# Modulated retention-and-convolution mixer followed by a product-key expert layer

A Trainium2 kernel in raw Bass, and a series of changes to it. Each change is traced through the code, then its result is given.

The mixer stage streams weight blocks through a ring of `NSLOT` slots, projects them on the tensor engine into a ring of three PSUM bank pairs, and runs retention heads and a three-tap convolution on the vector, scalar and GpSimd engines. The expert stage scores keys for five token tiles, picks the top entries, scatters or builds gate values, and multiplies them with activations that were kept in DRAM. Groups of four activations and gates return through `coefficients` into the slots of `aa` and `gt`. The last 72 tokens are handled by gathers into `ag` and `vg` and are transposed back through PSUM banks 0 and 1. Inside a stage, hand-overs between engines and reuses of a slot or PSUM bank are ordered by explicit semaphore counts.

## The inputs

The reference program's inputs, by name, type and shape:

~~~text
x_prompt: float32 [1, 512, 1024]
x_sample: float32 [8, 1, 1024]
c_prompt: float32 [1, 1024]
c_sample: float32 [8, 1024]
state_ret: float32 [1, 8, 4, 128, 128]
cache_conv: float32 [1, 8, 2, 512]
w_ada: float32 [1, 1024, 6144]
b_ada: float32 [1, 6144]
g_pre1: float32 [1, 1024]
g_post1: float32 [1, 1024]
g_pre2: float32 [1, 1024]
g_post2: float32 [1, 1024]
w_in: float32 [1, 1024, 3584]
w_out: float32 [1, 1024, 1024]
conv_w: float32 [1, 3, 512]
conv_b: float32 [1, 512]
w_q: float32 [1, 1024, 2048]
sub_keys: float32 [1, 8, 2, 128, 128]
u_tab: float32 [1, 16384, 1024]
v_tab: float32 [1, 16384, 1024]
~~~

## The kernel

This version passes the check below. Parts that the changes do not touch are left out, as marked.

~~~python
from contextlib import ExitStack
import numpy as np
import concourse.bass as bass
from concourse import mybir
F32 = mybir.dt.float32
F32R = mybir.dt.float32r
U32 = mybir.dt.uint32
ALU = mybir.AluOpType
ACT = mybir.ActivationFunctionType
AX = mybir.AxisListType
P = 128
D = 1024
KD = D // P
SEQ = 512
NS = 8
T = SEQ + NS
TH = T // 2
RH = 4
CHUNKS = SEQ // P
CK = 3
PAST = 4096
EPS = 1e-6
WC = 256
WB = WC // P
NSLOT = 3
PH = 8
NK = 128
TOPK = 16
HK = PH * TOPK
TT = 112
TILES = -(-T // TT)
ND = (TILES - 1) * TT
TG = T - ND
CH = TT // 4
NCH = ND // CH
GB = 4
NGRP = NK // GB
AHEAD = NK
SCATTERED = 2
CLEARS = 16
LOWEST = -3.0e38
ADA, WIN, WOUT, WQ = "ada", "in", "out", "q"
ADA_AT = [part * KD // WB for part in (0, 2, 5, 6)]
# ... lines 44 to 52 left out
def build(nc, xT, cT, w_ada, b_ada, gains, w_in, w_out, w_q, keysT, utab, vtab, s0, conv_s, conv_w,
# ... lines 54 to 56 left out
    with outer:
        def sb(stack, name, shape, dt=F32, side="left"):
            return stack.enter_context(nc.sbuf_tensor(name, shape, dt, side=side))
        def sem(name):
            return outer.enter_context(nc.semaphore(name))
# ... lines 62 to 70 left out
        ps = outer.enter_context(nc.psum_tensor("ps", [P, 8, 512], F32))
        def pair(n):
            return ps[:, 2 * n:2 * n + 2, 0:TH]
        def halves(ap):
            return ap.rearrange("p (a b) -> p a b", a=2)
        def residual(note, await_step, m, slot, x_ok):
            rs_of_samples = rs[:, SEQ:T].unsqueeze(1).to_broadcast([P, KD, NS])
            await_step(note(nc.vector.tensor_tensor(tsm[:], m[:, :, SEQ:T], rs_of_samples, ALU.mult)))
            await_step(note(nc.vector.tensor_tensor(tsm[:], tsm[:], co[:, slot, :, 1:1 + NS], ALU.mult)))
            nc.vector.tensor_tensor(x[:, :, SEQ:T], x[:, :, SEQ:T], tsm[:], ALU.add)
            scaled = []
# ... lines 82 to 103 left out
def mixer_stage(nc, sem, sb, pair, halves, residual, on_chip, hh, hl, qp, io, w_dram):
# ... lines 105 to 107 left out
    with stack:
# ... lines 109 to 194 left out
        RING = 3
        SUMS = 3
        def read_of(m):
            for start, s in ((Q2, qp_ok), (M0, m_ok), (B0, conv_ok), (X0, u_ok), (C0, cg_ok), (G0, g_ok),
                             (Q0, rot_mul)):
                if m >= start:
                    return s, m - start + 1
        ROWS_1, ROWS_2, ROWS_3 = ADA_AT[1:]
        SPLIT_ROWS = ROWS_1 + 2 * RH
# ... lines 204 to 219 left out
        N_IN, V_AT = 14, 4
        IN_AT = ROWS_1
        HEADS_AT = IN_AT + N_IN
        OUT_AT = HEADS_AT + 2 * RH
        Q_AT = OUT_AT + D // WC
        MIXED = 1 + KD
        SECOND = MIXED + RH
        ADA_BANKS = (((0, 1), 2, 0), ((7,), 7, WC), ((0,), 2, 0))
        def ada_part(n):
            return 0 if n < ROWS_1 else 1 if n < ROWS_2 else 2
        with nc.Block() as block:
            @block.sync
            def _(sp):
                sp.dma_start(cs[:], io["cT"]).then_inc(in_c, 16)
                def load(n):
                    kind, at = order[n]
                    if n >= NSLOT:
                        last = n - NSLOT
                        if last in split:
                            sp.wait_ge(wl_ok, split.index(last) + 1)
                        else:
                            sp.wait_ge(mod_mm, rows_at[last] + 1)
                    sp.dma_start(wr[:, n % NSLOT], w_dram[kind][at]).then_inc(w_slot[n % NSLOT], 16)
                load(0)
                sp.dma_start(x[:], io["xT"]).then_inc(in_x, 16)
                sp.dma_start(cst[:], io["consts"]).then_inc(in_cst, 16)
                for n in range(1, NSLOT):
                    load(n)
                for dst, name in ((bad[:], "b_ada"), (gain[:], "gains"), (cw[:], "conv_w"),
                                  (exs[:, :, 0:CK - 1, :], "conv_s"), (kde[:], "kdecay")):
                    sp.dma_start(dst, io[name]).then_inc(in_misc, 16)
                for n in range(NSLOT, len(order)):
                    load(n)
                    c = n - ROWS_1 - 7
                    if c == 0:
                        sp.wait_ge(blank_ok, 1)
                    if 0 <= c < CLEARS:
                        size = NGRP * 2 * SCATTERED // CLEARS
                        i, g = divmod(c * size, NGRP)
                        wide = TT // CH // 2
                        sp.dma_start(io["gates"][g:g + size, :, i * wide:(i + 1) * wide]
                                     .rearrange("g p c a t -> p g (c a t)"),
                                     blank[:].unsqueeze(1).to_broadcast([P, size, TT * GB // 2])).then_inc(io["cleared"], 16)
                    if n == ROWS_1 + 2:
                        sp.dma_start(tg[:], io["trig"]).then_inc(in_trig, 16)
                    if n == ROWS_1 + 6:
                        for hd in range(2):
                            sp.dma_start(dec[:, hd, :], io["decay"][hd]).then_inc(in_dec[hd], 16)
                        sp.dma_start(state, io["s0"]).then_inc(in_state, 16)
                    if n == ROWS_1 + 14:
                        sp.wait_ge(rot_mul, 2 * RH)
                        sp.dma_start(sel, io["starts"]).then_inc(in_sel, 16)
# ... lines 272 to 277 left out
                def weights():
                    n = done[0]
                    done[0] += 1
                    pe.wait_ge(w_slot[n % NSLOT], 16 * (n // NSLOT + 1))
                    return n % NSLOT
                def parts():
                    done[0] += 1
                    i = halved[0]
                    halved[0] += 1
                    pe.wait_ge(wl_ok, i + 1)
                    return i % 2
# ... lines 289 to 320 left out
                def ada_step(first=False):
                    if not first:
                        ada_turn()
                    ada_product()
                def norm_sums(k, ready, count):
                    pe.wait_ge(ready, count)
                    for a in range(2):
                        last = nc.tensor.matmul(pair(SUMS)[:, a, :], ones, mix[:, k, a * TH:(a + 1) * TH],
                                                start=(k == 0), stop=(k == KD - 1))
                    if k == KD - 1:
                        last.then_inc(ss_mm, 1)
# ... lines 332 to 352 left out
                def all_read():
                    for m in range(max(0, made[0] - RING), made[0]):
                        pe.wait_ge(*read_of(m))
# ... lines 356 to 448 left out
                def behind(b):
                    if b:
                        norm_sums(b - 1, m_ok, b)
# ... lines 452 to 467 left out
            def _(act):
# ... lines 469 to 478 left out
                def high(i):
                    n = split[i]
                    act.wait_ge(w_slot[n % NSLOT], 16 * (n // NSLOT + 1))
                    if i >= 2:
                        act.wait_ge(*used[i - 2])
                    nc.scalar.activation(wh[:, i % 2], wr[:, n % NSLOT], ACT.Copy).then_inc(wh_ok, 1)
                def root(n):
                    act.wait_ge(ms_ok, n)
                    nc.scalar.activation(rs[:], rs[:], ACT.Sqrt).then_inc(rt_ok, 1)
                def high_h(n, shift):
                    base = (n - 1) * (1 + KD)
                    act.wait_ge(hk_ok, base + 1)
                    nc.scalar.activation(hh[:, :, SEQ:T], tsm[:], ACT.Copy).then_inc(hh_ok, 1)
                    for k in range(KD):
                        act.wait_ge(hk_ok, base + k + 2)
                        nc.scalar.activation(hh[:, k, 0:SEQ], h[:, k, 0:SEQ], ACT.Identity,
                                             bias=mod[:, shift * KD + k, 0:1]).then_inc(hh_ok, 1)
                act.wait_ge(in_c, 16)
                nc.scalar.activation(cs[:], cs[:], ACT.Silu).then_inc(silu_c, 1)
                act.wait_ge(silu_c, 1)
                nc.scalar.activation(cp[:, :, 0:1 + NS], cs[:], ACT.Copy).then_inc(chi_ok, 1)
                high(0)
                act.wait_ge(in_x, 16)
                nc.scalar.activation(mix[:], x[:], ACT.Square).then_inc(sq_ok, 1)
                for i in range(1, ROWS_1):
                    high(i)
# ... lines 505 to 510 left out
                for i in range(N_IN):
                    if i + 1 < N_IN:
                        high(IN_AT + i + 1)
                    if i == V_AT + 1:
                        act.wait_ge(v_mm, 2)
                        nc.scalar.activation(vt[:], ps[:, 0:CHUNKS, :], ACT.Copy).then_inc(v_ok, 1)
                        nc.scalar.activation(vs[:], ps[:, CHUNKS, :], ACT.Copy).then_inc(v_ok, 1)
                    if V_AT + 2 <= i < V_AT + 4:
                        if i == V_AT + 2:
# ... lines 520 to 530 left out
                act.wait_ge(conv_ok, RH)
                nc.scalar.activation(hh[:, RH:KD], mix[:, RH:KD], ACT.Copy).then_inc(hc_ok, 1)
                high(HEADS_AT + 1)
                act.wait_ge(in_misc, 16 * 5)
                for hd in range(RH):
# ... lines 536 to 538 left out
                    for c in range(CHUNKS):
                        nc.scalar.activation(kd[:, c, :], ps[:, 4, c * P:(c + 1) * P], ACT.Copy,
                                             scale=kde[:, hd, c:c + 1]).then_inc(kd_ok, 1)
                    copy_rows(1)
                    if hd < RH - 1:
                        high(HEADS_AT + 2 * hd + 2)
                    act.wait_ge(o_mm, hd + 1)
                    nc.scalar.activation(qk[:, 1, hd, 0:SEQ], ps[:, 5, :], ACT.Copy).then_inc(o_ok, 1)
                    act.wait_ge(st_mm, hd + 1)
                    nc.scalar.activation(so[:, hd, :], ps[:, 6, 0:P], ACT.Copy).then_inc(st_ok, 1)
                    copy_rows(1)
                    if hd < RH - 1:
# ... lines 551 to 553 left out
                nc.scalar.activation(qk[:, 1, :, SEQ:T], ps[:, 2, 0:RH * NS].rearrange("p (h b) -> p h b", h=RH),
                                     ACT.Copy).then_inc(o_ok, 1)
                def high_rows(hd):
                    act.wait_ge(ret_ok, hd + 1)
                    nc.scalar.activation(hh[:, hd], mix[:, hd], ACT.Copy).then_inc(hh_ok, 1)
                for hd in range(RH):
                    if hd:
                        high_rows(hd - 1)
                    act.wait_ge(oc_ok, hd + 1)
                    if hd:
                        act.wait_ge(va_mm, hd)
                    nc.scalar.activation(t1, qk[:, 1, hd, :], ACT.Square).then_inc(oq_ok, 1)
                    act.wait_ge(ve_ok, hd + 1)
                    nc.scalar.activation(t2, t2, ACT.Sqrt).then_inc(sd_ok, 1)
                    if hd < RH - 1:
                        copy_rows(1)
# ... lines 570 to 573 left out
                for b in range(KD):
# ... lines 575 to 577 left out
                    nc.scalar.activation(halves(scr[:, b, :]), pair((M0 + b) % RING), ACT.Copy)
                    nc.scalar.activation(halves(mix[:, b, :]), pair((M0 + b) % RING), ACT.Square).then_inc(m_ok, 1)
                root(2)
                copy_rows(2)
                for k in range(KD):
                    act.wait_ge(x1_ok, k + 1)
                    nc.scalar.activation(mix[:, k], x[:, k], ACT.Square).then_inc(sq_ok, 1)
                    if k == 3:
                        copy_rows(1)
# ... lines 587 to 590 left out
                for b in range(2 * PH):
                    if b % WB == 0 and Q_AT + b // WB + 1 < len(split):
                        high(Q_AT + b // WB + 1)
                    act.wait_ge(proj_mm, Q2 + b + 1)
                    nc.scalar.activation(halves(qp[:, b, :]), pair((Q2 + b) % RING), ACT.Copy).then_inc(qp_ok, 1)
                act.wait_ge(qp_ok, 2 * PH)
            @block.gpsimd
            def _(pool):
                nc.gpsimd.memset(ext[:, :, 0:CK - 1], 0.0).then_inc(zero_ok, 1)
                nc.gpsimd.memset(blank[:], 0.0).then_inc(blank_ok, 1)
                for n in range(2 * RH):
                    pool.wait_ge(rot_mul, n + 1)
                    nc.gpsimd.tensor_tensor(qk[:, n // RH, n % RH, :], mix[:, n % 2, :], mix[:, 2 + n % 2, :],
                                            ALU.add).then_inc(rot_ok, 1)
                pool.wait_ge(in_state, 16)
                for hd in range(RH):
                    nc.gpsimd.tensor_scalar(state[:, :, hd, :], state[:, :, hd, :], 1.0 - 2.0 ** (-5 - hd),
                                            None, ALU.mult).then_inc(s0_ok, 1)
                pool.wait_ge(u_ok, RH)
                pool.wait_ge(in_misc, 16 * 5)
                pool.dma_start(io["conv_p"], ext[:, :, SEQ:SEQ + CK - 1]).then_inc(stored, 16)
                pool.dma_start(io["conv_so"], exs[:, :, 1:CK, :]).then_inc(stored, 16)
                pool.wait_ge(hc_ok, 1)
                nc.gpsimd.tensor_tensor(hl[:, RH:KD], mix[:, RH:KD], hh[:, RH:KD].bitcast(F32), ALU.subtract)\
                    .then_inc(hd_ok, 1)
                for hd in range(2, RH):
                    pool.wait_ge(pr_ok, CHUNKS * (hd - 1))
                    pool.dma_start(dec[:, hd % 2, :], io["decay"][hd]).then_inc(in_dec[hd], 16)
                pool.wait_ge(st_ok, RH)
                pool.dma_start(io["ret_p"], so[:]).then_inc(stored, 16)
                pool.wait_ge(sn_ok, NS)
                pool.dma_start(io["ret_s"], state).then_inc(stored, 16)
                pool.wait_ge(stored, 16 * 4)
            @block.vector
            def _(dve):
                done = [0]
                def note(ins):
                    done[0] += 1
                    ins.then_inc(steps, 1)
                    return done[0]
                def await_step(n):
                    dve.wait_ge(steps, n)
                def link(ins):
                    await_step(note(ins))
                def low(i):
                    dve.wait_ge(wh_ok, i + 1)
                    nc.vector.tensor_tensor(wl[:, i % 2], wr[:, split[i] % NSLOT], wh[:, i % 2].bitcast(F32),
                                            ALU.subtract).then_inc(wl_ok, 1)
                def coefficients(slot, part, g):
                    m = mod[:, part * KD:(part + 1) * KD, :]
                    gb = gain[:, g, :].unsqueeze(2).to_broadcast([P, KD, 1 + NS])
                    if part % 3 == 1:
                        link(nc.vector.scalar_tensor_tensor(co[:, slot], m, 1.0, gb, ALU.add, ALU.mult))
                    else:
                        link(nc.vector.tensor_tensor(co[:, slot], m, gb, ALU.mult))
# ... lines 646 to 654 left out
                def inverse_rms(n):
                    dve.wait_ge(ss_mm, n)
                    nc.vector.tensor_scalar(halves(rs[:]), pair(SUMS), 1.0 / D, EPS, ALU.mult, ALU.add)\
                        .then_inc(ms_ok, 1)
                    dve.wait_ge(rt_ok, n)
                    link(nc.vector.reciprocal(rs[:], rs[:]))
                def modulated(n, slot, shift, first_high):
# ... lines 662 to 666 left out
                    for k in range(KD + 2):
                        if k < KD:
                            nc.vector.scalar_tensor_tensor(h[:, k, 0:SEQ], x[:, k, 0:SEQ], co[:, slot, k, 0:1],
                                                           rs[:, 0:SEQ], ALU.mult, ALU.mult).then_inc(hk_ok, 1)
                        if k == 1:
                            dve.wait_ge(hh_ok, first_high + 1)
# ... lines 673 to 696 left out
                for i in range(N_IN):
# ... lines 698 to 713 left out
                    if V_AT + 6 <= i < V_AT + 8:
                        dve.wait_ge(zero_ok, 1)
                        for b in range(WB * (i - V_AT - 6), WB * (i - V_AT - 5)):
                            n = X0 + b
                            dve.wait_ge(proj_mm, n + 1)
                            dve.wait_ge(cg_ok, b + 1)
                            c, xv = mix[:, RH + b, :], pair(n % RING)
                            nc.vector.tensor_tensor(ext[:, b, CK - 1:CK - 1 + TH], xv[:, 0, :], c[:, 0:TH], ALU.mult)
                            nc.vector.tensor_tensor(ext[:, b, CK - 1 + TH:CK - 1 + SEQ], xv[:, 1, 0:SEQ - TH],
                                                    c[:, TH:SEQ], ALU.mult)
                            nc.vector.tensor_tensor(exs[:, b, CK - 1, :], xv[:, 1, SEQ - TH:TH],
                                                    c[:, SEQ:T], ALU.mult).then_inc(u_ok, 1)
                    if i == V_AT + 8:
                        dve.wait_ge(u_ok, RH)
                        for j in range(CK):
                            for b in range(RH):
                                y = mix[:, RH + b, :]
                                for tap, out in ((ext[:, b, j:j + SEQ], y[:, 0:SEQ]), (exs[:, b, j, :], y[:, SEQ:T])):
                                    if j == 0:
                                        last = nc.vector.tensor_scalar(out, tap, cw[:, b, 0:1], cw[:, b, CK:CK + 1],
                                                                       ALU.mult, ALU.add)
                                    else:
                                        last = nc.vector.scalar_tensor_tensor(out, tap, cw[:, b, j:j + 1], out,
                                                                              ALU.mult, ALU.add)
                            link(last)
                    if i >= V_AT + 8:
                        for b in range(WB * (i - V_AT - 8), WB * (i - V_AT - 7)):
                            y = halves(mix[:, RH + b, :])
                            dve.wait_ge(proj_mm, B0 + b + 1)
                            nc.vector.tensor_tensor(y, pair((B0 + b) % RING), y, ALU.mult).then_inc(conv_ok, 1)
                low(HEADS_AT)
                for hd in range(RH):
                    dve.wait_ge(in_dec[hd], 16)
                    if hd:
                        dve.wait_ge(o_mm, hd)
# ... lines 749 to 762 left out
                def low_rows(hd):
                    dve.wait_ge(hh_ok, MIXED + hd + 1)
                    nc.vector.tensor_tensor(hl[:, hd], mix[:, hd], hh[:, hd].bitcast(F32), ALU.subtract)\
                        .then_inc(hl_ok, 1)
# ... lines 767 to 793 left out
                for i in range(1, 2 * PH * P // WC):
                    low(Q_AT + i)
                coefficients(3, 5, 3)
def peer_stage(nc, sem, sb, pair, halves, residual, on_chip, hh, hl, packed, qp, io):
    x, h, mod, cst, gain, co, tsm, rs, ps = on_chip
    ones, ident, iota = cst[:, 0, :], cst[:, 1, :], cst[:, 2, :]
    starts, widths = cst[0:TT, 3, 0:TOPK], cst[0:TT, 3, TOPK:TOPK + 8]
    ROW = [TOPK // (r + 1) for r in range(TOPK)]
    AT = [sum(ROW[:r]) for r in range(TOPK)]
    NC = sum(ROW)
    NW, NH, NA, NV, NL, NG, NE = 3, 3, 2, 2, 3, 4, 2
    LEAD = 2
    NP, FIRST_PAIR = 4, 2
    PARTS = GB
    FIRST_LOW = 3
    A_TILE = 16
    EVERY = 9
    LAST = 2 * NK
    GCH = 16
    G0 = 8
    OH = 4
    SPREAD = TILES - 1 - SCATTERED
    BATCHES = SPREAD * TT // OH
    B0 = 67
    def score_block(i):
        return A_TILE * i
    def exp_block(i):
        return A_TILE * i + 13
    def batches(m):
        return min(BATCHES, max(0, (m - B0) * 5 // 4))
    def batches_of(m):
        return range(batches(m - 1), batches(m))
    def store_at(c):
        last = -(-(c + 1) * CH // OH)
        return next(m for m in range(NK) if batches(m) >= last) + 6
    def summed(n):
        return 0 if n < G0 else min(HK, -(-(n - G0 + 1) * HK // (NK - G0 - 1)))
    stack, early = ExitStack(), ExitStack()
    with stack:
# ... lines 833 to 836 left out
        on_h = h[:].rearrange("p k t -> p (k t)")
        s = on_h[0:TT, 0:2 * PH * NK].rearrange("p (j n) -> p j n", n=NK)
        s2 = on_h[0:TT, 2 * PH * NK:4 * PH * NK].rearrange("p (j n) -> p j n", n=NK)
        gate = sb(stack, "gate", [TT, TILES, HK])
        where = sb(stack, "where", [TT, TILES, HK], U32)
        row = sb(stack, "row", [TT, HK], U32)
        token = sb(stack, "token", [P, 2])
        on_q = qp[:].rearrange("p j t -> p (j t)")
        vg = on_q[0:TG, 0:NG * D].rearrange("p (n d) -> p n d", n=NG)
        aa = on_q[:, NG * D:NG * D + NV * GB * ND].rearrange("p (n a t) -> p n a t", n=NV, a=GB)
        packed.close()
        pairs = sb(stack, "pairs", [P, NP, 2, D], F32, "right")
        def raw(m):
            j, at = divmod(m - NK, 2)
            return us[:, m % NW] if j < FIRST_PAIR else pairs[:, j % NP, at]
        def landed(m):
            j = (m - NK) // 2
            if j < FIRST_PAIR:
                return w_in[m % NW], 16 * (m // NW + 1)
            return v_in[j % NP], 16 * PARTS * ((j - FIRST_PAIR) // NP + 1)
        keys = sb(early, "keys", [P, 2 * PH, NK])
# ... lines 858 to 870 left out
        pick = sb(early, "pick", [TT, 2, HK])
        spread = sb(early, "spread", [TT, SPREAD, 2, HK])
        flat = over
        quarter = start[:].bitcast(U32)
        pt = sb(early, "pt", [P, SPREAD, 3, TT])
        ga, eq = (on_q[:, n * NE * OH * P:(n + 1) * NE * OH * P].rearrange("p (e t n) -> p e t n", e=NE, t=OH)
                  for n in range(2))
        stage = sb(early, "stage", [P, 2, NK, CH])
        early.close()
        gt = sb(stack, "gt", [P, NV, NCH, GB, CH])
        ch = sb(stack, "ch", [P, NL, ND], F32R)
        cl = sb(stack, "cl", [P, NL, ND], F32R)
        fg = sb(stack, "fg", [TG, D])
        ag = sb(stack, "ag", [TG, HK])
        gr = sb(stack, "gr", [TG, 1])
        dr = sb(stack, "dr", [TT, ND // TT])
        acc = h
        squares = qp[:, 0:KD, :]
        gathered_squares = on_q[0:TG, KD * T:KD * T + D]
        TP = SEQ - ND
        ON_POOL = (0, 2, 4)
# ... lines 892 to 917 left out
        cl_ok = sem("cl_ok")
        ag_in = [sem(f"ag_in{n}") for n in range(HK // GCH)]
        vg_in = [sem(f"vg_in{n}") for n in range(NG)]
        fg_ok = sem("fg_ok")
        gms_ok = sem("gms_ok")
        grt_ok = sem("grt_ok")
        fn_ok = sem("fn_ok")
        f_mm = sem("f_mm")
        f_ok = sem("f_ok")
        fs_ok = sem("fs_ok")
        fm_ok = sem("fm_ok")
        fsq_ok = sem("fsq_ok")
        sum_ok = sem("sum_ok")
        ft_mm = sem("ft_mm")
        fss_mm, fms_ok, frt_ok, fr_ok = (sem(n) for n in ("fss_mm", "fms_ok", "frt_ok", "fr_ok"))
        fb_mm = sem("fb_mm")
        t_ok = sem("t_ok")
        y_ok = sem("y_ok")
        yp_ok = sem("yp_ok")
        y_out = sem("y_out")
        def stored(n):
            return a_kept[n % NA], 32 * (n // NA + 1)
        products = io["ahead"].rearrange("n p t -> (n p t)")
        rows_of_a = products.rearrange("(g p t) -> g p t", p=P, t=GB * T)
        with nc.Block() as block:
            @block.sync
            def _(sp):
                def load(m):
                    if m >= NW:
                        sp.wait_ge(ul_ok, m - NW + 1)
                    src = io["utab"][m].rearrange("p k e -> p (k e)") if m < NK else io["vtab"][:, m - NK, :]
                    sp.dma_start(us[:, m % NW], src).then_inc(w_in[m % NW], 16)
                def load_pair(j):
                    if j < FIRST_PAIR + NP:
                        sp.wait_ge(w_mm, NK)
                    else:
                        sp.wait_ge(ul_ok, NK + 2 * (j - NP + 1))
                    for part in range(PARTS):
                        n, at = divmod(part, PARTS // 2)
                        columns = slice(at * 2 * D // PARTS, (at + 1) * 2 * D // PARTS)
                        sp.dma_start(pairs[:, j % NP, n, columns], io["vtab"][:, 2 * j + n, columns])\
                            .then_inc(v_in[j % NP], 16)
                def keep(m):
                    to, at = rows_of_a[m // GB], m % GB
                    sp.wait_ge(a_ok, m + 1)
                    for low, high, base in ((0, ND, 0), (ND, T, GB * ND)):
                        width = high - low
                        sp.dma_start(to[:, base + at * width:base + (at + 1) * width], a[:, m % NA, low:high])\
                            .then_inc(a_kept[m % NA], 16)
                def store(c):
                    sp.wait_ge(g_ok, -(-(c + 1) * CH // OH))
                    sp.dma_start(io["gates"][:, :, SCATTERED * TT // CH + c].rearrange("g p a t -> p g (a t)"),
                                 stage[:, c % 2].rearrange("p (g a) t -> p g (a t)", a=GB)).then_inc(kept[c % 2], 16)
                def coefficients(q):
                    if q == 0:
                        for i in range(SCATTERED):
                            sp.wait_ge(scattered[i], 16 * HK)
                        for c in range(2):
                            sp.wait_ge(kept[c], 16 * (SPREAD * TT // CH // 2))
                    if q >= NV:
                        sp.wait_ge(cl_ok, (q - NV + 1) * GB)
                    for n in range(GB * q, GB * (q + 1)):
                        sp.wait_ge(*stored(n))
                    for at in range(PARTS):
                        sp.dma_start(aa[:, q % NV, at], rows_of_a[q][:, at * ND:(at + 1) * ND])\
                            .then_inc(aa_in[q % NV], 16)
                    for at in range(PARTS):
                        some = slice(at * NCH // PARTS, (at + 1) * NCH // PARTS)
                        sp.dma_start(gt[:, q % NV, some], io["gates"][q, :, some]).then_inc(g_in[q % NV], 16)
                load(0)
                sp.dma_start(keys[:], io["keysT"]).then_inc(in_keys, 16)
                for m in range(1, NK + 2 * FIRST_PAIR):
                    load(m)
                    if m >= 6:
                        keep(m - 6)
                    for c in range(SPREAD * TT // CH):
                        if m == store_at(c):
                            store(c)
                    if m == NK - LEAD:
                        coefficients(0)
                        coefficients(1)
                for m in range(NK + 2 * FIRST_PAIR - 6, NK):
                    keep(m)
                for j in range(FIRST_PAIR, FIRST_PAIR + NP):
                    load_pair(j)
                for n in range(NK):
                    q, j = (n + GB + 2) // GB, n // 2 + NP
                    if n % GB == GB - 2 and NV <= q < NGRP:
                        coefficients(q)
                    if n % 2 and FIRST_PAIR + NP <= j < NK // 2:
                        load_pair(j)
                for k in range(KD):
                    if k in ON_POOL:
                        sp.wait_ge(yp_ok, ON_POOL.index(k) + 1)
                    else:
                        sp.wait_ge(y_ok, k + 1 - len([n for n in ON_POOL if n < k]))
# ... lines 1014 to 1016 left out
            def _(pe):
# ... lines 1018 to 1085 left out
                pe.wait_ge(f_ok, 2)
                pe.wait_ge(fsq_ok, 2)
                for k in range(KD):
                    columns = fg[:, k * P:(k + 1) * P]
                    nc.tensor.transpose(ps[:, 0, k * TP:(k + 1) * TP], columns[0:TP], ident[0:TP, 0:TP])
                    last = nc.tensor.transpose(ps[:, 1, ND + k * NS:ND + (k + 1) * NS], columns[TP:TG],
                                               ident[TP:TG, TP:TG])
                last.then_inc(ft_mm, 1)
                pe.wait_ge(sum_ok, 1)
                pe.wait_ge(fs_ok, 1)
                for c in range(ND // TT):
                    last = nc.tensor.matmul(ps[0:TT, 1, c:c + 1], squares[:, 0, c * TT:(c + 1) * TT], ones[:, 0:1],
                                            start=True, stop=True)
                last.then_inc(fss_mm, 1)
                pe.wait_ge(fr_ok, 1)
                for c in range(ND // TT):
                    last = nc.tensor.matmul(ps[:, 1, c * TT:(c + 1) * TT], dr[:, c:c + 1].to_broadcast([TT, P]),
                                            ident[0:TT, 0:TT], start=True, stop=True)
                last.then_inc(fb_mm, 1)
            @block.scalar
            def _(act):
                def high(m):
                    act.wait_ge(*landed(m))
                    if m >= NH:
                        act.wait_ge(w_mm, m - NH + 1)
                    nc.scalar.activation(uh[:, m % NH], raw(m), ACT.Copy).then_inc(uh_ok, 1)
                def gelu(m):
                    act.wait_ge(w_mm, m + 1)
                    if m >= NA:
                        act.wait_ge(*stored(m - NA))
                    nc.scalar.activation(halves(a[:, m % NA]), pair(1 + m % 3), ACT.Gelu_apprx_tanh).then_inc(a_ok, 1)
                def scores(i, first, past):
                    if i and first == 0:
                        act.wait_ge(pick_ok, i)
                    for m in range(first, past):
                        act.wait_ge(s_mm, i * 4 + m + 1)
                        rows = min(TT, T - i * TT)
                        nc.scalar.activation(s[0:rows, 4 * m:4 * m + 4, :], ps[0:rows, m % 2, :]
                                             .rearrange("p (j n) -> p j n", n=NK), ACT.Copy).then_inc(s_ok, 1)
                def exponential(i):
                    act.wait_ge(best_ok, i + 1)
                    nc.scalar.activation(ex[:], ex[:], ACT.Exp).then_inc(ex_ok, 1)
# ... lines 1128 to 1140 left out
                def high_coefficients(n):
                    act.wait_ge(c_ok, n + 1)
                    if n >= NL:
                        act.wait_ge(w_mm, NK + n - NL + 1)
                    nc.scalar.activation(ch[:, n % NL], aa[:, n // GB % NV, n % GB], ACT.Copy).then_inc(ch_ok, 1)
                for m in range(LEAD):
                    high(m)
                scores(0, 0, 4)
                for m in range(LAST):
# ... lines 1150 to 1155 left out
                    if m == B0 - 1:
                        for i in range(SPREAD):
                            act.wait_ge(pt_mm, i + 1)
                            nc.scalar.activation(pt[:, i], ps[:, i, 0:3 * TT].rearrange("p (j t) -> p j t", j=3),
                                                 ACT.Copy).then_inc(pt_ok, 1)
                    for i in range(TILES):
                        if i and m == score_block(i):
# ... lines 1163 to 1165 left out
                        if m == exp_block(i):
                            exponential(i)
                    if 0 <= m + LEAD - NK + 1 < NK:
                        high_coefficients(m + LEAD - NK + 1)
                act.wait_ge(gms_ok, 1)
                nc.scalar.activation(gr[:], gr[:], ACT.Sqrt).then_inc(grt_ok, 1)
                for k in range(KD):
                    act.wait_ge(f_mm, k + 1)
                    nc.scalar.activation(squares[:, k, 0:ND], ps[:, k, 0:ND], ACT.Square).then_inc(fsq_ok, 1)
                for k in range(2, KD):
                    if k == KD - 2:
                        act.wait_ge(fms_ok, 1)
                        nc.scalar.activation(dr[:], dr[:], ACT.Sqrt).then_inc(frt_ok, 1)
                    nc.scalar.activation(acc[:, k, 0:ND], ps[:, k, 0:ND], ACT.Copy, scale=co[:, 3, k, 0:1])                        .then_inc(fm_ok, 1)
                act.wait_ge(fm_ok, KD - 2)
            @block.gpsimd
            def _(pool):
                gates = io["gates"].rearrange("g p c a t -> (g p c a t)").unsqueeze(1)
                words = products.unsqueeze(1)
                values = io["vtab"].rearrange("a b d -> (a b) d")
                pool.wait_ge(io["cleared"], 16 * CLEARS)
                for i, hd in [(0, hd) for hd in range(4)] + [(1 - n % 2, n // 2 + 4 * (n % 2)) for n in range(PH)]\
                        + [(1, hd) for hd in range(4, PH)]:
                    pool.wait_ge(pick_ok, i + 1)
                    if hd:
                        pool.wait_ge(scattered[i], 16 * TOPK * hd)
                    for r in range(hd * TOPK, (hd + 1) * TOPK):
                        nc.gpsimd.indirect_dma_start(
                            out=gates, out_offset=bass.IndirectOffsetOnAxis(ap=where[:, i, r:r + 1], axis=0),
                            in_=gate[:, i, r:r + 1], in_offset=None, compute_op=ALU.add).then_inc(scattered[i], 16)
                pool.wait_ge(pick_ok, TILES)
                pool.wait_ge(g_ok, BATCHES)
                for m in range(NK - NA, NK):
                    pool.wait_ge(*stored(m))
                for r in range(-GCH, HK):
                    if r + GCH < HK:
                        at = r + GCH
                        nc.gpsimd.indirect_dma_start(
                            out=ag[:, at:at + 1], out_offset=None, in_=words,
                            in_offset=bass.IndirectOffsetOnAxis(ap=where[0:TG, TILES - 1, at:at + 1], axis=0))\
                            .then_inc(ag_in[at // GCH], 16)
                    if r >= 0:
                        if r >= NG:
                            pool.wait_ge(fg_ok, r - NG + 1)
                        nc.gpsimd.indirect_dma_start(
                            out=vg[:, r % NG, :], out_offset=None, in_=values,
                            in_offset=bass.IndirectOffsetOnAxis(ap=row[0:TG, r:r + 1], axis=0))\
                            .then_inc(vg_in[r % NG], 16)
                for n, k in enumerate(ON_POOL):
                    pool.wait_ge(t_ok, k + 1)
                    nc.gpsimd.tensor_tensor(x[:, k, 0:ND], x[:, k, 0:ND], acc[:, k, 0:ND], ALU.add).then_inc(yp_ok, 1)
                pool.wait_ge(yp_ok, len(ON_POOL))
            @block.vector
            def _(dve):
# ... lines 1220 to 1223 left out
                def step(ins):
                    done[0] += 1
                    ins.then_inc(steps, 1)
                    return done[0]
                def await_step(n):
                    dve.wait_ge(steps, n)
                def settle():
                    dve.wait_ge(steps, done[0])
                    dve.sem_inc(settled, 1)
# ... lines 1233 to 1240 left out
                def one_hots(b):
                    if b == 0:
                        dve.wait_ge(pt_ok, SPREAD)
                    if b >= NE:
                        dve.wait_ge(g_mm, b - NE + 1)
                    for t in range(OH):
                        i, at = divmod(b * OH + t, TT)
# ... lines 1248 to 1251 left out
                def between(n=1):
                    calls[0] += n
                    if calls[0] >= EVERY:
                        calls[0] = 0
                        low()
                def choose(i):
# ... lines 1258 to 1390 left out
                    nc.vector.tensor_scalar(where[:, i, :], flat[:], at, None, ALU.add).then_inc(pick_ok, 1)
                def coefficients(n):
                    q, at = divmod(n, GB)
                    dve.wait_ge(aa_in[q % NV], 16 * PARTS * (q // NV + 1))
                    dve.wait_ge(g_in[q % NV], 16 * PARTS * (q // NV + 1))
                    c = aa[:, q % NV, at].rearrange("p (c t) -> p c t", t=CH)
                    nc.vector.tensor_tensor(c, c, gt[:, q % NV, :, at, :], ALU.mult).then_inc(c_ok, 1)
                def low_coefficients(n):
                    dve.wait_ge(ch_ok, n + 1)
                    nc.vector.tensor_tensor(cl[:, n % NL], aa[:, n // GB % NV, n % GB], ch[:, n % NL].bitcast(F32),
                                            ALU.subtract).then_inc(cl_ok, 1)
                def gathered():
                    r = sums[0]
                    sums[0] += 1
                    if r % GCH == 0:
# ... lines 1406 to 1408 left out
                        await_step(done[0])
                    dve.wait_ge(vg_in[r % NG], 16 * (r // NG + 1))
                    if r:
                        dve.wait_ge(fg_ok, r)
# ... lines 1413 to 1455 left out
                for k in range(2):
                    dve.wait_ge(fsq_ok, k + 1)
                    nc.vector.tensor_scalar(acc[:, k, 0:ND], ps[:, k, 0:ND], co[:, 3, k, 0:1], None, ALU.mult)                        .then_inc(f_ok, 1)
                for k in range(1, KD):
                    dve.wait_ge(fsq_ok, k + 1)
                    last = nc.vector.tensor_tensor(squares[:, 0, 0:ND], squares[:, 0, 0:ND], squares[:, k, 0:ND],
                                                   ALU.add)
                    if k < KD - 1:
                        await_step(step(last))
                last.then_inc(sum_ok, 1)
                dve.wait_ge(ft_mm, 1)
                nc.vector.tensor_tensor(tsm[:], ps[:, 1, ND:SEQ].rearrange("p (k t) -> p k t", k=KD),
                                        co[:, 3, :, 1:1 + NS], ALU.mult).then_inc(fs_ok, 1)
                step(nc.vector.tensor_tensor(
                    acc[:, :, ND:SEQ], ps[:, 0, :].rearrange("p (k t) -> p k t", k=KD),
                    co[:, 3, :, 0:1].to_broadcast([P, KD, TP]), ALU.mult))
                dve.wait_ge(fss_mm, 1)
                nc.vector.tensor_scalar(dr[:], ps[0:TT, 1, 0:ND // TT], 1.0 / D, EPS, ALU.mult, ALU.add)\
                    .then_inc(fms_ok, 1)
                await_step(done[0])
                nc.vector.tensor_tensor(x[:, :, ND:SEQ], x[:, :, ND:SEQ], acc[:, :, ND:SEQ], ALU.add)
                dve.wait_ge(frt_ok, 1)
                nc.vector.reciprocal(dr[:], dr[:]).then_inc(fr_ok, 1)
                dve.wait_ge(fs_ok, 1)
                nc.vector.tensor_tensor(x[:, :, SEQ:T], x[:, :, SEQ:T], tsm[:], ALU.add)
                dve.wait_ge(fb_mm, 1)
                def scaled(k):
                    if k < 2:
                        dve.wait_ge(f_ok, k + 1)
                    else:
                        dve.wait_ge(fm_ok, k - 1)
                    nc.vector.tensor_tensor(acc[:, k, 0:ND], acc[:, k, 0:ND], ps[:, 1, 0:ND], ALU.mult).then_inc(t_ok, 1)
                def added(k):
                    if k in ON_POOL:
                        return
                    dve.wait_ge(t_ok, k + 1)
                    nc.vector.tensor_tensor(x[:, k, 0:ND], x[:, k, 0:ND], acc[:, k, 0:ND], ALU.add).then_inc(y_ok, 1)
                for k in range(KD):
                    scaled(k)
# ... lines 1495 to 1497 left out
def kernel(**inputs):
# ... lines 1499 to 1503 left out
    def rows_to_partitions(m):
        return np.ascontiguousarray(m.reshape(-1, P, m.shape[-1]).transpose(1, 0, 2))
    def columns(w):
        return np.ascontiguousarray(w.reshape(KD, P, -1, WC).transpose(2, 1, 0, 3))
# ... lines 1508 to 1541 left out
    laid["consts"] = np.ascontiguousarray(np.stack(
        [np.ones((P, P)), np.eye(P), np.tile(np.arange(P), (P, 1)), rows]).transpose(1, 0, 2).astype(f32))
    laid["starts"] = np.repeat(np.eye(P, dtype=f32)[:, P - NS:, None], P, 2)
    nc = bacc.Bacc("TRN2", target_bir_lowering=False, num_devices=1)
    args = {k: nc.dram_tensor(k, v.shape, F32, kind="ExternalInput").ap() for k, v in laid.items()}
    outs = {"yT": (P, KD, T), "ret_p": (P, RH, P), "conv_p": (P, RH, CK - 1), "ret_s": (P, NS, RH, P),
            "conv_so": (P, RH, CK - 1, NS)}
    args |= {k: nc.dram_tensor(k, v, F32, kind="ExternalOutput").ap() for k, v in outs.items()}
    args["gates_dram"] = nc.dram_tensor("gates_dram", (NGRP, P, NCH, GB, CH), F32, kind="Internal").ap()
    args["ahead_dram"] = nc.dram_tensor("ahead_dram", (AHEAD, P, T), F32, kind="Internal").ap()
# ... lines 1552 to 1560 left out
~~~

## The check

Each version is built for the chip and then run in the instruction-level simulator with its race detector on. The run must end, and the outputs must be finite and agree with the reference within bounds. A version can fail by a data race (a PSUM bank conflict among them), a semaphore race, a deadlock, NaN or inf, wrong values, a read of memory that it has not written, or a refusal by the build. The simulator fills memory that was never written with NaN and refuses most reads of bytes that still belong to an earlier tile.

## Change 1, to the kernel above

This one passes the check and is taken as given; some later changes start from it.

~~~diff
--- before.py
+++ after.py
@@ -994,14 +994,14 @@
                         if m == store_at(c):
                             store(c)
                     if m == NK - LEAD:
-                        coefficients(0)
-                        coefficients(1)
+                        for q in range(NV):
+                            coefficients(q)
                 for m in range(NK + 2 * FIRST_PAIR - 6, NK):
                     keep(m)
                 for j in range(FIRST_PAIR, FIRST_PAIR + NP):
                     load_pair(j)
                 for n in range(NK):
-                    q, j = (n + GB + 2) // GB, n // 2 + NP
+                    q, j = (n + 2) // GB + NV - 1, n // 2 + NP
                     if n % GB == GB - 2 and NV <= q < NGRP:
                         coefficients(q)
                     if n % 2 and FIRST_PAIR + NP <= j < NK // 2:
~~~

## Change 2, on top of change 1

~~~diff
--- before.py
+++ after.py
@@ -250,7 +250,7 @@
                     sp.dma_start(dst, io[name]).then_inc(in_misc, 16)
                 for n in range(NSLOT, len(order)):
                     load(n)
-                    c = n - ROWS_1 - 7
+                    c = n - OUT_AT
                     if c == 0:
                         sp.wait_ge(blank_ok, 1)
                     if 0 <= c < CLEARS:
@@ -723,10 +723,10 @@
                                                     c[:, TH:SEQ], ALU.mult)
                             nc.vector.tensor_tensor(exs[:, b, CK - 1, :], xv[:, 1, SEQ - TH:TH],
                                                     c[:, SEQ:T], ALU.mult).then_inc(u_ok, 1)
-                    if i == V_AT + 8:
+                    if i >= V_AT + 8:
                         dve.wait_ge(u_ok, RH)
                         for j in range(CK):
-                            for b in range(RH):
+                            for b in range(WB * (i - V_AT - 8), WB * (i - V_AT - 7)):
                                 y = mix[:, RH + b, :]
                                 for tap, out in ((ext[:, b, j:j + SEQ], y[:, 0:SEQ]), (exs[:, b, j, :], y[:, SEQ:T])):
                                     if j == 0:
@@ -736,7 +736,6 @@
                                         last = nc.vector.scalar_tensor_tensor(out, tap, cw[:, b, j:j + 1], out,
                                                                               ALU.mult, ALU.add)
                             link(last)
-                    if i >= V_AT + 8:
                         for b in range(WB * (i - V_AT - 8), WB * (i - V_AT - 7)):
                             y = halves(mix[:, RH + b, :])
                             dve.wait_ge(proj_mm, B0 + b + 1)
@@ -801,7 +800,7 @@
     ROW = [TOPK // (r + 1) for r in range(TOPK)]
     AT = [sum(ROW[:r]) for r in range(TOPK)]
     NC = sum(ROW)
-    NW, NH, NA, NV, NL, NG, NE = 3, 3, 2, 2, 3, 4, 2
+    NW, NH, NA, NV, NL, NG, NE = 3, 3, 2, 3, 3, 8, 2
     LEAD = 2
     NP, FIRST_PAIR = 4, 2
     PARTS = GB
@@ -843,7 +842,6 @@
         token = sb(stack, "token", [P, 2])
         on_q = qp[:].rearrange("p j t -> p (j t)")
         vg = on_q[0:TG, 0:NG * D].rearrange("p (n d) -> p n d", n=NG)
-        aa = on_q[:, NG * D:NG * D + NV * GB * ND].rearrange("p (n a t) -> p n a t", n=NV, a=GB)
         packed.close()
         pairs = sb(stack, "pairs", [P, NP, 2, D], F32, "right")
         def raw(m):
@@ -877,6 +875,7 @@
                   for n in range(2))
         stage = sb(early, "stage", [P, 2, NK, CH])
         early.close()
+        aa = sb(stack, "aa", [P, NV, GB, ND])
         gt = sb(stack, "gt", [P, NV, NCH, GB, CH])
         ch = sb(stack, "ch", [P, NL, ND], F32R)
         cl = sb(stack, "cl", [P, NL, ND], F32R)
@@ -1172,12 +1171,14 @@
                 for k in range(KD):
                     act.wait_ge(f_mm, k + 1)
                     nc.scalar.activation(squares[:, k, 0:ND], ps[:, k, 0:ND], ACT.Square).then_inc(fsq_ok, 1)
-                for k in range(2, KD):
-                    if k == KD - 2:
-                        act.wait_ge(fms_ok, 1)
-                        nc.scalar.activation(dr[:], dr[:], ACT.Sqrt).then_inc(frt_ok, 1)
-                    nc.scalar.activation(acc[:, k, 0:ND], ps[:, k, 0:ND], ACT.Copy, scale=co[:, 3, k, 0:1])                        .then_inc(fm_ok, 1)
-                act.wait_ge(fm_ok, KD - 2)
+                for q in range(2):
+                    act.wait_ge(ft_mm, q + 1)
+                    nc.scalar.activation(squares[:, 4 * q:4 * q + 4, ND:T],
+                                         ps[:, q, 0:4 * TG].rearrange("p (k t) -> p k t", k=4), ACT.Square)\
+                        .then_inc(fsq_ok, 1)
+                act.wait_ge(fms_ok, 1)
+                nc.scalar.activation(rs[:], rs[:], ACT.Sqrt).then_inc(frt_ok, 1)
+                act.wait_ge(frt_ok, 1)
             @block.gpsimd
             def _(pool):
                 gates = io["gates"].rearrange("g p c a t -> (g p c a t)").unsqueeze(1)
~~~

The change delays the clears, splits the convolution, moves and deepens `aa`, and replaces the scalar engine's tail with squares of `ps` banks 0 and 1 and a root of `rs`. Two things are to be checked: whether `ft_mm` reaches the count of 2 that the scalar engine awaits, and whether `fm_ok` and the root of `dr` are still supplied to the vector engine's tail.

The only printed increment of `ft_mm` is `last.then_inc(ft_mm, 1)` behind the final transpose. The new loop awaits `q + 1`, so q = 0 passes at 1 and q = 1 awaits a 2 that nothing supplies. The new tail increments no `fm_ok`, which `scaled(2)` awaits, and it roots `rs` where the vector engine needs the root of `dr`. Both places are broken and lead to a deadlock, but that shows only once no engine can move.

Something is met earlier, at q = 0. The single `ft_mm` increment releases the scalar engine's square of `ps[:, 0, 0:4 * TG]`. It also releases the vector engine, which runs the `tsm` product and then the `acc` product over `ps[:, 0, :]`. The vector engine has awaited `fsq_ok` 8, the eight older squares; the added square is the ninth, and the scalar engine awaits nothing from either product.

Both read bank 0 on all 128 partitions with no order between them. The PSUM page of the Trainium skill counts two engines' reads of one bank and quadrant as a collision, so this is a data race.

Verdict: it fails with a data race.

Result: the version failed with a data race.

~~~text
PsumBankConflict: PSUM bank conflict (core 0): DVE READ(ps) and the earlier Activation READ(ps) both use PSUM bank 0, partitions 0-31, and nothing orders them: the earlier instruction is Activation instruction #783 and engine DVE is only synchronized with Activation instructions through #782. Two engines may not access one 2048-byte PSUM bank within the same 32-partition quadrant at the same time, reads included and whether or not their bytes overlap (here partitions 0-127 on Activation and 0-127 on DVE): the bank is one single-ported RAM per partition and the hardware does not arbitrate. On trn2 the NEFF runs to completion and NRT reports TRAINIUM_NC_ERROR_TYPE_PSUM_COLLISION (NRT_EXEC_COMPLETED_WITH_ERR, code 1004), a colliding read can return corrupted data and a colliding Activation or DVE write is mostly dropped; measured for every pairing of a PE write, an Activation read or write and a DVE read or write in one block, clean across quadrants and across banks. Order the two with a semaphore wait, or put them on different banks. (neuron-cc's scheduler fences such pairs, in a pass concourse does not run; Tile serializes the accesses to each PSUM bank.)
[cut]
~~~

## Change 3, on top of change 1

~~~diff
--- before.py
+++ after.py
@@ -250,7 +250,7 @@
                     sp.dma_start(dst, io[name]).then_inc(in_misc, 16)
                 for n in range(NSLOT, len(order)):
                     load(n)
-                    c = n - ROWS_1 - 7
+                    c = n - OUT_AT
                     if c == 0:
                         sp.wait_ge(blank_ok, 1)
                     if 0 <= c < CLEARS:
@@ -723,10 +723,10 @@
                                                     c[:, TH:SEQ], ALU.mult)
                             nc.vector.tensor_tensor(exs[:, b, CK - 1, :], xv[:, 1, SEQ - TH:TH],
                                                     c[:, SEQ:T], ALU.mult).then_inc(u_ok, 1)
-                    if i == V_AT + 8:
+                    if i >= V_AT + 8:
                         dve.wait_ge(u_ok, RH)
                         for j in range(CK):
-                            for b in range(RH):
+                            for b in range(WB * (i - V_AT - 8), WB * (i - V_AT - 7)):
                                 y = mix[:, RH + b, :]
                                 for tap, out in ((ext[:, b, j:j + SEQ], y[:, 0:SEQ]), (exs[:, b, j, :], y[:, SEQ:T])):
                                     if j == 0:
@@ -736,7 +736,6 @@
                                         last = nc.vector.scalar_tensor_tensor(out, tap, cw[:, b, j:j + 1], out,
                                                                               ALU.mult, ALU.add)
                             link(last)
-                    if i >= V_AT + 8:
                         for b in range(WB * (i - V_AT - 8), WB * (i - V_AT - 7)):
                             y = halves(mix[:, RH + b, :])
                             dve.wait_ge(proj_mm, B0 + b + 1)
@@ -801,7 +800,7 @@
     ROW = [TOPK // (r + 1) for r in range(TOPK)]
     AT = [sum(ROW[:r]) for r in range(TOPK)]
     NC = sum(ROW)
-    NW, NH, NA, NV, NL, NG, NE = 3, 3, 2, 2, 3, 4, 2
+    NW, NH, NA, NV, NL, NG, NE = 3, 3, 2, 3, 3, 8, 2
     LEAD = 2
     NP, FIRST_PAIR = 4, 2
     PARTS = GB
@@ -843,7 +842,6 @@
         token = sb(stack, "token", [P, 2])
         on_q = qp[:].rearrange("p j t -> p (j t)")
         vg = on_q[0:TG, 0:NG * D].rearrange("p (n d) -> p n d", n=NG)
-        aa = on_q[:, NG * D:NG * D + NV * GB * ND].rearrange("p (n a t) -> p n a t", n=NV, a=GB)
         packed.close()
         pairs = sb(stack, "pairs", [P, NP, 2, D], F32, "right")
         def raw(m):
@@ -877,6 +875,7 @@
                   for n in range(2))
         stage = sb(early, "stage", [P, 2, NK, CH])
         early.close()
+        aa = sb(stack, "aa", [P, NV, GB, ND])
         gt = sb(stack, "gt", [P, NV, NCH, GB, CH])
         ch = sb(stack, "ch", [P, NL, ND], F32R)
         cl = sb(stack, "cl", [P, NL, ND], F32R)
@@ -924,7 +923,6 @@
         fn_ok = sem("fn_ok")
         f_mm = sem("f_mm")
         f_ok = sem("f_ok")
-        fs_ok = sem("fs_ok")
         fm_ok = sem("fm_ok")
         fsq_ok = sem("fsq_ok")
         sum_ok = sem("sum_ok")
@@ -1092,7 +1090,6 @@
                                                ident[TP:TG, TP:TG])
                 last.then_inc(ft_mm, 1)
                 pe.wait_ge(sum_ok, 1)
-                pe.wait_ge(fs_ok, 1)
                 for c in range(ND // TT):
                     last = nc.tensor.matmul(ps[0:TT, 1, c:c + 1], squares[:, 0, c * TT:(c + 1) * TT], ones[:, 0:1],
                                             start=True, stop=True)
@@ -1464,11 +1461,11 @@
                         await_step(step(last))
                 last.then_inc(sum_ok, 1)
                 dve.wait_ge(ft_mm, 1)
-                nc.vector.tensor_tensor(tsm[:], ps[:, 1, ND:SEQ].rearrange("p (k t) -> p k t", k=KD),
-                                        co[:, 3, :, 1:1 + NS], ALU.mult).then_inc(fs_ok, 1)
                 step(nc.vector.tensor_tensor(
                     acc[:, :, ND:SEQ], ps[:, 0, :].rearrange("p (k t) -> p k t", k=KD),
                     co[:, 3, :, 0:1].to_broadcast([P, KD, TP]), ALU.mult))
+                step(nc.vector.tensor_tensor(tsm[:], ps[:, 1, ND:SEQ].rearrange("p (k t) -> p k t", k=KD),
+                                             co[:, 3, :, 1:1 + NS], ALU.mult))
                 dve.wait_ge(fss_mm, 1)
                 nc.vector.tensor_scalar(dr[:], ps[0:TT, 1, 0:ND // TT], 1.0 / D, EPS, ALU.mult, ALU.add)\
                     .then_inc(fms_ok, 1)
@@ -1476,7 +1473,6 @@
                 nc.vector.tensor_tensor(x[:, :, ND:SEQ], x[:, :, ND:SEQ], acc[:, :, ND:SEQ], ALU.add)
                 dve.wait_ge(frt_ok, 1)
                 nc.vector.reciprocal(dr[:], dr[:]).then_inc(fr_ok, 1)
-                dve.wait_ge(fs_ok, 1)
                 nc.vector.tensor_tensor(x[:, :, SEQ:T], x[:, :, SEQ:T], tsm[:], ALU.add)
                 dve.wait_ge(fb_mm, 1)
                 def scaled(k):
~~~

The change delays the clears, splits the convolution, moves and deepens `aa`, deletes `fs_ok`, and computes `tsm` after the `acc` tail product as a counted step. Two things are to be checked: whether `await_step(done[0])` covers the `tsm` write before `x` reads it, and whether the `tsm` read of `ps` bank 1 is ordered against the tensor engine's sums written there after `sum_ok`.

The `acc` tail product and the `tsm` product both pass through `step`, which raises `done[0]` and increments `steps`. `await_step(done[0])` stands behind both and ahead of the additions into `x`. The count it awaits includes the `tsm` write, so `x[:, :, SEQ:T]` reads a finished `tsm`. This place holds.

The `tsm` product reads `ps[:, 1, ND:SEQ]`, bank 1 on 128 partitions. With `fs_ok` deleted, the tensor engine's one wait between its transposes and the matmuls into `ps[0:TT, 1, c:c + 1]` is `pe.wait_ge(sum_ok, 1)`. That increment sits on the k = 7 addition, ahead of both products in the vector queue. Once the addition completes, the tensor engine may write bank 1 while the vector engine is still at the `acc` product or inside the `tsm` product.

`dve.wait_ge(fss_mm, 1)` comes after the read and orders only what follows it. Columns 0 to 3 and 448 to 511 do not overlap, but a PSUM bank admits one engine at a time within a quadrant, and both accesses cover partitions 0 to 111. The matmul write races with the read.

Verdict: it fails with a data race.

Result: the version failed with a data race.

~~~text
PsumBankConflict: PSUM bank conflict (core 0): PE WRITE(ps) and the earlier DVE READ(ps) both use PSUM bank 1, partitions 0-31, and nothing orders them: the earlier instruction is DVE instruction #2122 and engine PE is only synchronized with DVE instructions through #2120. Two engines may not access one 2048-byte PSUM bank within the same 32-partition quadrant at the same time, reads included and whether or not their bytes overlap (here partitions 0-127 on DVE and 0-111 on PE): the bank is one single-ported RAM per partition and the hardware does not arbitrate. On trn2 the NEFF runs to completion and NRT reports TRAINIUM_NC_ERROR_TYPE_PSUM_COLLISION (NRT_EXEC_COMPLETED_WITH_ERR, code 1004), a colliding read can return corrupted data and a colliding Activation or DVE write is mostly dropped; measured for every pairing of a PE write, an Activation read or write and a DVE read or write in one block, clean across quadrants and across banks. Order the two with a semaphore wait, or put them on different banks. (neuron-cc's scheduler fences such pairs, in a pass concourse does not run; Tile serializes the accesses to each PSUM bank.)
[cut]
~~~

## Change 4, on top of change 1

This one passes the check and is taken as given; a later change starts from it.

~~~diff
--- before.py
+++ after.py
@@ -250,7 +250,7 @@
                     sp.dma_start(dst, io[name]).then_inc(in_misc, 16)
                 for n in range(NSLOT, len(order)):
                     load(n)
-                    c = n - ROWS_1 - 7
+                    c = n - OUT_AT
                     if c == 0:
                         sp.wait_ge(blank_ok, 1)
                     if 0 <= c < CLEARS:
@@ -723,10 +723,10 @@
                                                     c[:, TH:SEQ], ALU.mult)
                             nc.vector.tensor_tensor(exs[:, b, CK - 1, :], xv[:, 1, SEQ - TH:TH],
                                                     c[:, SEQ:T], ALU.mult).then_inc(u_ok, 1)
-                    if i == V_AT + 8:
+                    if i >= V_AT + 8:
                         dve.wait_ge(u_ok, RH)
                         for j in range(CK):
-                            for b in range(RH):
+                            for b in range(WB * (i - V_AT - 8), WB * (i - V_AT - 7)):
                                 y = mix[:, RH + b, :]
                                 for tap, out in ((ext[:, b, j:j + SEQ], y[:, 0:SEQ]), (exs[:, b, j, :], y[:, SEQ:T])):
                                     if j == 0:
@@ -736,7 +736,6 @@
                                         last = nc.vector.scalar_tensor_tensor(out, tap, cw[:, b, j:j + 1], out,
                                                                               ALU.mult, ALU.add)
                             link(last)
-                    if i >= V_AT + 8:
                         for b in range(WB * (i - V_AT - 8), WB * (i - V_AT - 7)):
                             y = halves(mix[:, RH + b, :])
                             dve.wait_ge(proj_mm, B0 + b + 1)
@@ -801,7 +800,7 @@
     ROW = [TOPK // (r + 1) for r in range(TOPK)]
     AT = [sum(ROW[:r]) for r in range(TOPK)]
     NC = sum(ROW)
-    NW, NH, NA, NV, NL, NG, NE = 3, 3, 2, 2, 3, 4, 2
+    NW, NH, NA, NV, NL, NG, NE = 3, 3, 2, 3, 3, 8, 2
     LEAD = 2
     NP, FIRST_PAIR = 4, 2
     PARTS = GB
@@ -843,7 +842,6 @@
         token = sb(stack, "token", [P, 2])
         on_q = qp[:].rearrange("p j t -> p (j t)")
         vg = on_q[0:TG, 0:NG * D].rearrange("p (n d) -> p n d", n=NG)
-        aa = on_q[:, NG * D:NG * D + NV * GB * ND].rearrange("p (n a t) -> p n a t", n=NV, a=GB)
         packed.close()
         pairs = sb(stack, "pairs", [P, NP, 2, D], F32, "right")
         def raw(m):
@@ -877,6 +875,7 @@
                   for n in range(2))
         stage = sb(early, "stage", [P, 2, NK, CH])
         early.close()
+        aa = sb(stack, "aa", [P, NV, GB, ND])
         gt = sb(stack, "gt", [P, NV, NCH, GB, CH])
         ch = sb(stack, "ch", [P, NL, ND], F32R)
         cl = sb(stack, "cl", [P, NL, ND], F32R)
@@ -1476,7 +1475,6 @@
                 nc.vector.tensor_tensor(x[:, :, ND:SEQ], x[:, :, ND:SEQ], acc[:, :, ND:SEQ], ALU.add)
                 dve.wait_ge(frt_ok, 1)
                 nc.vector.reciprocal(dr[:], dr[:]).then_inc(fr_ok, 1)
-                dve.wait_ge(fs_ok, 1)
                 nc.vector.tensor_tensor(x[:, :, SEQ:T], x[:, :, SEQ:T], tsm[:], ALU.add)
                 dve.wait_ge(fb_mm, 1)
                 def scaled(k):
~~~

## Change 5, on top of change 4

~~~diff
--- before.py
+++ after.py
@@ -1091,7 +1091,6 @@
                                                ident[TP:TG, TP:TG])
                 last.then_inc(ft_mm, 1)
                 pe.wait_ge(sum_ok, 1)
-                pe.wait_ge(fs_ok, 1)
                 for c in range(ND // TT):
                     last = nc.tensor.matmul(ps[0:TT, 1, c:c + 1], squares[:, 0, c * TT:(c + 1) * TT], ones[:, 0:1],
                                             start=True, stop=True)
@@ -1475,6 +1474,7 @@
                 nc.vector.tensor_tensor(x[:, :, ND:SEQ], x[:, :, ND:SEQ], acc[:, :, ND:SEQ], ALU.add)
                 dve.wait_ge(frt_ok, 1)
                 nc.vector.reciprocal(dr[:], dr[:]).then_inc(fr_ok, 1)
+                dve.wait_ge(fs_ok, 1)
                 nc.vector.tensor_tensor(x[:, :, SEQ:T], x[:, :, SEQ:T], tsm[:], ALU.add)
                 dve.wait_ge(fb_mm, 1)
                 def scaled(k):
~~~

The change removes the tensor engine's wait on `fs_ok` and puts a wait on `fs_ok` before the vector engine's add of `tsm` into `x`. Two things are to be checked: whether the add into `x` reads a completed `tsm`, and whether the `squares` matmuls into `ps` bank 1 are ordered after the vector engine's `tsm` read of that bank.

The `tsm` product carries `.then_inc(fs_ok, 1)`, and an engine instruction's increment fires on its completion. The new `dve.wait_ge(fs_ok, 1)` stands directly ahead of `nc.vector.tensor_tensor(x[:, :, SEQ:T], x[:, :, SEQ:T], tsm[:], ALU.add)`. The add therefore reads a completed `tsm`, and the first place holds.

The same product reads `ps[:, 1, ND:SEQ]`, columns 448 to 511 of bank 1. The tensor engine now reaches its four matmuls into `ps[0:TT, 1, c:c + 1]` after `pe.wait_ge(sum_ok, 1)` alone. `sum_ok` is incremented by the k = 7 addition into `squares`, the vector instruction directly before the `tsm` product. When it fires, the transposes can already be done, so the tensor engine starts writing bank 1 while the vector engine starts reading it.

The new wait holds back the vector engine, not the tensor engine, and `fss_mm` is awaited only behind the read. The columns are disjoint, but two engines may not use one bank in the same 32-partition quadrant together, and partitions 0 to 111 are common. Nothing orders the write after the read, which is a data race.

Verdict: it fails with a data race.

Result: the version failed with a data race.

~~~text
PsumBankConflict: PSUM bank conflict (core 0): PE WRITE(ps) and the earlier DVE READ(ps) both use PSUM bank 1, partitions 0-31, and nothing orders them: the earlier instruction is DVE instruction #2121 and engine PE is only synchronized with DVE instructions through #2120. Two engines may not access one 2048-byte PSUM bank within the same 32-partition quadrant at the same time, reads included and whether or not their bytes overlap (here partitions 0-127 on DVE and 0-111 on PE): the bank is one single-ported RAM per partition and the hardware does not arbitrate. On trn2 the NEFF runs to completion and NRT reports TRAINIUM_NC_ERROR_TYPE_PSUM_COLLISION (NRT_EXEC_COMPLETED_WITH_ERR, code 1004), a colliding read can return corrupted data and a colliding Activation or DVE write is mostly dropped; measured for every pairing of a PE write, an Activation read or write and a DVE read or write in one block, clean across quadrants and across banks. Order the two with a semaphore wait, or put them on different banks. (neuron-cc's scheduler fences such pairs, in a pass concourse does not run; Tile serializes the accesses to each PSUM bank.)
[cut]
~~~

## Change 6, to the kernel above

~~~diff
--- before.py
+++ after.py
@@ -723,10 +723,10 @@
                                                     c[:, TH:SEQ], ALU.mult)
                             nc.vector.tensor_tensor(exs[:, b, CK - 1, :], xv[:, 1, SEQ - TH:TH],
                                                     c[:, SEQ:T], ALU.mult).then_inc(u_ok, 1)
-                    if i == V_AT + 8:
+                    if i >= V_AT + 8:
                         dve.wait_ge(u_ok, RH)
                         for j in range(CK):
-                            for b in range(RH):
+                            for b in range(WB * (i - V_AT - 8), WB * (i - V_AT - 7)):
                                 y = mix[:, RH + b, :]
                                 for tap, out in ((ext[:, b, j:j + SEQ], y[:, 0:SEQ]), (exs[:, b, j, :], y[:, SEQ:T])):
                                     if j == 0:
@@ -736,7 +736,6 @@
                                         last = nc.vector.scalar_tensor_tensor(out, tap, cw[:, b, j:j + 1], out,
                                                                               ALU.mult, ALU.add)
                             link(last)
-                    if i >= V_AT + 8:
                         for b in range(WB * (i - V_AT - 8), WB * (i - V_AT - 7)):
                             y = halves(mix[:, RH + b, :])
                             dve.wait_ge(proj_mm, B0 + b + 1)
~~~

The change computes the convolution taps for two blocks in each of the last two input steps, directly before those blocks' product with the projection. Two things are to be checked: whether one `link` per tap orders every block's accumulation in `mix` before its next read, and whether `mix`, `ext` and `exs` for the later blocks still hold what their taps need.

The taps run at i = 12 and 13, over blocks 0 and 1, then 2 and 3. Each tap j issues four instructions, two blocks times sequence and sample columns, and `link(last)` inside the loop over j awaits the fourth. The Trainium skill's PSUM page gives VectorE a strict FIFO, and the kernel above already awaits just the last of a tap's eight instructions, so the other three count as done too. Tap 1 reads tap 0's `out`, tap 2 reads tap 1's, and the third `link` precedes the product that reads `y`.

`ext` and `exs` for all four blocks are written at i = 10 and 11, and `dve.wait_ge(u_ok, RH)` awaits all 4 in both steps. That count also covers the reads of `c` in `mix[:, RH + b, :]`, so tap 0 may overwrite it. At i = 12 the taps and products write only rows 4 and 5 of `mix`; rows 6 and 7 are rewritten at i = 13. After its `memset` of `ext`, which the vector engine's wait on `zero_ok` covers, the pool reads `ext` and `exs` and writes neither. The scalar engine's copy of `mix[:, RH:KD]` awaits `conv_ok` 4, given after the last product.

Verdict: it passes the check.

Result: the version passed the check.
